# A change to a kernel

A Trainium2 kernel in raw Bass. Each change is traced through the code before it is run; then its result is given, and at the end why.

## The inputs

From the reference program:

~~~python
D_MODEL = 1024
BATCH = 1
SEQ = 256
DEPTH = 2
CTX_LEN = 256
GRID_W = 64
EPS = 1e-6
MLSTM_HEADS = 4
MLSTM_HEAD_DIM = D_MODEL // 8
MLSTM_WIDTH = MLSTM_HEADS * MLSTM_HEAD_DIM
MLSTM_CHUNK = 128
FORGET_BIAS = 4.0
SGU_GROUPS = 4
SGU_WIDTH = D_MODEL // 4
SGU_CHUNK = 128
CONV_WIDTH = D_MODEL // 4
CONV_K = 31
MIX_WIDTH = MLSTM_WIDTH + SGU_WIDTH + CONV_WIDTH
FFN_HIDDEN = int(math.ceil(8 * D_MODEL / 3 / 256)) * 256
Q_OFF = 0
K_OFF = MLSTM_WIDTH
V_OFF = 2 * MLSTM_WIDTH
O_OFF = 3 * MLSTM_WIDTH
GATE_OFF = 4 * MLSTM_WIDTH
SGU_OFF = GATE_OFF + 4 * MLSTM_HEADS
CONV_OFF = SGU_OFF + 2 * SGU_WIDTH
IN_COLS = CONV_OFF + 2 * CONV_WIDTH
HEAD_DIM = 64
N_HEADS = D_MODEL // HEAD_DIM
HEADS_A = N_HEADS // 2
HEADS_B = N_HEADS - HEADS_A
GQA_GROUP = 4
KV_A = HEADS_A // GQA_GROUP
KV_B = HEADS_B // GQA_GROUP
WINDOW = 128
Q_BLOCK = 128
HEADS_C = D_MODEL // (2 * HEAD_DIM)
FFN_HIDDEN_2 = ((8 * D_MODEL // 3 + 255) // 256) * 256
ROPE_THETA = 10000.0
NEG_INF = -1e30
def setup_inputs(seed=0):
    out = dict(first_inputs(seed))
    for name, value in second_inputs(seed + 1).items():
        if name != "x":
            out[name + "_2"] = value
    return out
def setup_inputs(seed=0):
    import zlib
    import numpy as np
    out = dict(_drawn_inputs(seed))
    spreads = {}
    factors = {'norm1_g': 5.265,
     'mlstm_g': 8.0,
     'sgu_ln_g': 8.0,
     'sgu_ln_b': 8.0,
     'sgu_b': 8.0,
     'conv_b': 8.0,
     'conv_ln_g': 8.0,
     'conv_ln_b': 8.0,
     'norm2_g': 6.511,
     'final_g': 2.76,
     'norm_mix_w_2': 8.0,
     'norm_ffn_w_2': 6.717,
     'ev_qn_a_2': 8.0,
     'ev_kn_a_2': 8.0,
     'ev_qn_b_2': 8.0,
     'ev_kn_b_2': 8.0,
     'ev_sink_a_2': 8.0,
     'od_qn_2': 8.0,
     'od_kn_2': 8.0,
     'od_lq1_2': 64.0,
     'od_lk1_2': 64.0,
     'od_lq2_2': 4.819,
     'od_lk2_2': 53.261,
     'od_subln_2': 64.0}
    for name, (base, spread) in spreads.items():
        noise = np.random.default_rng([zlib.crc32(name.encode()), seed]).standard_normal(out[name].shape)
        drawn = base * np.exp(spread * noise) if base else spread * noise
        out[name] = __import__('jax').numpy.asarray(drawn.astype(out[name].dtype))
    for name, factor in factors.items():
        out[name] = (out[name] * factor).astype(out[name].dtype)
    return out
~~~

## The kernel

This version passes the check below. Parts that the changes do not touch are left out, as marked.

~~~python
import math
import numpy as np
import concourse.bass as bass
from concourse import mybir
from concourse.alu_op_type import AluOpType as ALU
F32 = mybir.dt.float32
F32R = mybir.dt.float32r
ACT = mybir.ActivationFunctionType
AX = mybir.AxisListType
P = 128
D = 1024
KD = D // P
SEQ = 256
TOK = 2 * SEQ
TC = TOK // P
X, C = slice(0, SEQ), slice(SEQ, TOK)
EPS = 1e-6
GRID_W = 64
# ... lines 19 to 30 left out
B_MOD, N1, N2 = 0, 48, 56
B_QKVO, B_SC, M_G, SL_G, SL_B, C_B, CL_G, CL_B, B_GATE = 64, 80, 88, 92, 94, 96, 98, 100, 102
QN_A, KN_A, QN_B, KN_B, SUB, SINK = 64, 65, 66, 67, 68, 69
FINAL_G = 32
G_TAB, CW_TAB, L_TAB = 0, 1, (2, 3, 4, 5)
# ... lines 36 to 40 left out
GROUPS, PAIRS, LINKS = 4, 6, 6
ODD_TILES = tuple(8 * part + 2 * i + t for i in range(4) for part in (1, 0, 2) for t in range(2))
ODD_NORMED = tuple(e for e in range(24) if ODD_TILES[e] < 16)
STEPS = ((2, 3, 0, 1), (3, 2, 1, 0))
# ... lines 45 to 51 stand in the diff
        self.sem, self.begin, n = nc.alloc_semaphore(name), {}, 0
        for part, count in parts:
            self.begin[part] = n
            self.begin[part, "end"] = n = n + count
    def at(self, part, i):
        return self.sem, self.begin[part] + i + 1
    def end(self, part):
        return self.sem, self.begin[part, "end"]
# ... lines 60 to 63 left out
class Plan:
# ... lines 65 to 70 left out
    def items(self):
        A = self.A
        self.item, self.proj, self.outp, self.gu, self.down = [], {}, {}, {}, {}
        def add(*a):
            self.item.append(Item(*a))
            return len(self.item) - 1
        for L in range(4):
# ... lines 78 to 97 left out
    def schedule(self):
        self.mod_steps, self.mod_turn, self.mod_end = {}, {}, {}
# ... lines 100 to 102 left out
        for L, down0, down1 in ((0, range(0, 8, 2), range(6)), (2, (0, 4), ())):
            if L == 2:
                places += [(("mlstm", 1, e), self.proj[1][-1]) for e in range(1, 9)]
                places += [(("proj", 2, e), self.proj[2][e // 2]) for e in range(4, 12)]
            places += [(("hidden", L, f), self.gu[L, f // 2][1]) for f in range(12)]
            places += [(("down", L, 0, f), self.down[L, 0][f]) for f in down0]
            places += [(("hidden", L, f), self.gu[L, f // 2][1]) for f in range(12, 22)]
            places += [(("down", L, 1, f), self.down[L, 1][f]) for f in down1]
        assert len(places) == 4 * 3 * KD
# ... lines 112 to 118 stand in the diff
        turns = [("proj", 0, 13), ("proj", 0, 23), ("hidden", 0, 8), ("down", 0, 0, 7), ("hidden", 0, 20), ("down", 0, 1, 6),
                 ("mlstm", 1, 9), ("out", 2, 0), ("hidden", 2, 8), ("hidden", 2, 14), ("down", 2, 1, 0)]
        for third, place in enumerate(turns):
            self.mod_turn[place] = third + 1
    def memory(self):
        nc = self.nc
        def sb(name, *shape):
            return nc.alloc_sbuf_tensor(name, list(shape), F32)
        self.ident, self.mean_d, self.mean_c = sb("ident", P, P), sb("mean_over_d", P, P), sb("mean_over_256", P, P)
# ... lines 128 to 130 left out
        self.eps = sb("eps", P, 1)
        self.zrow, self.orow = sb("zeros_row", 64, P), sb("ones_row", 64, P)
        self.xT = sb("xT", P, KD, TOK)
        self.ring = sb("weight_slots", P, SLOTS, SLOT)
        self.w_high = nc.alloc_sbuf_tensor("weights_high", [P, 2, SLOT], F32R)
        self.w_low = nc.alloc_sbuf_tensor("weights_low", [P, 2, SLOT], F32R)
        self.cols = sb("parameter_columns", P, 6, P)
        self.mods = sb("modulation", P, 4, 2, 48)
# ... lines 139 to 144 stand in the diff
        self.side = sb("modulation_slots", P, SIDES, THIRD)
        self.decay = sb("state_decay", P, 2, TC, HEADS)
        self.carried_m, self.minus_end_m = sb("carried_maximum", 64, 5), sb("minus_maximum_at_end", 64, 4)
        at = nc.alloc_sbuf_tensor_at
        room = nc.sbuf_base + (-nc.sbuf_base) % 64
        sb("rows_of_a_block", P, 4 * (2 * P + P) + 2 * KD * 16 + 16)
# ... lines 151 to 166 left out
        self.scr = at("scratch", [P, SCR], F32, offset=scr_at)
        self.h_high = at("input_high", [P, KD, TOK], F32R, offset=scr_at + 2048 * 4)
        self.h_low = at("input_low", [P, KD, TOK], F32R, offset=scr_at + (2048 + KD * TOK) * 4)
        self.bank = [nc.alloc_psum_tensor(f"bank{b}", [P, 512], F32) for b in range(8)]
# ... lines 171 to 220 left out
    def column(self, table, at, n=1):
        return self.cols[:, table, at:at + n]
    def even_key(self, a, kv, half):
        ps = slice(64 * half, 64 * half + 64)
# ... lines 225 to 232 stand in the diff
    def signals(self):
        nc = self.nc
        def S(name, *parts):
            return Signal(nc, name, parts)
        layers = range(4)
        self.vectors_in, self.columns_in = S("conditions_loaded", (0, 16)), S("columns_loaded", (0, 32))
        self.inputs_in = [nc.alloc_semaphore(f"input_{name}_loaded") for name in ("x", "ctx")]
        self.tables_in, self.context_in = S("tables_loaded", (0, 11 * 16)), S("next_context_loaded", (0, 16))
        self.slot_filled = [nc.alloc_semaphore(f"weight_slot_filled{s}") for s in range(SLOTS)]
        self.side_filled = [nc.alloc_semaphore(f"modulation_slot_filled{s}") for s in range(SIDES)]
# ... lines 243 to 254 stand in the diff
        self.first_squared = S("first_squares_made", *((p, KD) for p in halves))
        self.squared = S("squares_made", *((p, KD * kinds[p]) for p in order))
        self.square_joined, self.square_added = S("squares_joined", *((p, (KD - 2) * n) for p, n in kinds.items())), S(
            "squares_added", *kinds.items())
        self.final_var = S("final_variances", (0, 2))
        self.root = S("rstd_steps", *((p, 2) for p in [
            "first", ("out", 0), ("ffn", 0), ("out", 1), "context", ("ffn", 1), "final", ("out", 2), ("ffn", 2), ("out", 3)]))
        normed = [x for L in layers for x in (
            (("mix", L), 16), (("ffn", L), KD * (N_OUT[L] // SEQ)))]
        self.norm_t, self.norm_high, self.norm_low = S("inputs_scaled", *normed), S("inputs_high", *normed), S("inputs_low", *normed)
# ... lines 265 to 317 left out
def sync_program(m, sp):
    def step(s):
        third, k = divmod(s, KD)
# ... lines 321 to 326 stand in the diff
        it = m.item[g]
        if g >= SLOTS:
            sp.wait_ge(*m.low_made.at(0, 2 * (g - SLOTS) + 1))
        s = g % SLOTS
        sp.dma_start(m.ring[:, s, 0:it.k * it.c].rearrange("p (k c) -> p k c", k=it.k), it.src).then_inc(m.slot_filled[s], 16)
# ... lines 332 to 345 stand in the diff
def pool_program(m, pool):
    yT = m.yT
    def join_squares(place, t, squared, kinds=1):
        for k in range(1, KD - 1):
            for q in range(kinds):
                i, n = kinds * k + q, kinds * (k - 2) + q
                o = m.sq_sum[:, q, t]
                pool.wait_ge(*squared.at(place, i))
                if k > 1:
                    pool.wait_ge(*m.square_joined.at(place, n))
                pool.tensor_tensor(o, yT[:, 2 + q, t] if k == 1 else o, yT[:, 2 + i % 4, t], ALU.add).then_inc(m.square_joined.sem, 1)
    for half, t in enumerate((X, C)):
        join_squares(("first", half), t, m.first_squared)
    for L in range(4):
        n = slice(0, N_OUT[L])
        if L < 2:
            pool.wait_ge(*m.tile_done.at(0, m.item[m.proj[L][-1]].last_tile))
# ... lines 363 to 369 left out
def tensor_program(m, pe):
    bank, ident, xT, yT, big = m.bank, m.ident, m.xT, m.yT, m.big
    h_high, h_low = m.h_high, m.h_low
    def mm(o, w, r, start, stop, shared=False):
        return pe.matmul(o, w, r, start=start, stop=stop, skip_group_check=shared)
    def mm3(o, w, x, start, stop):
        mm(o, w[0], x[0], start, False)
        mm(o, w[0], x[1], False, False)
        return mm(o, w[1], x[0], False, stop)
    def turn(o, a):
        return pe.transpose(o, a, ident[0:a.shape[0], 0:a.shape[0]])
    def weights(g, half):
        pe.wait_ge(*m.low_made.at(0, 2 * g + half))
    def mod_step(s):
        third, k = divmod(s, KD)
        pe.wait_ge(m.side_filled[s % SIDES], 16 * (s // SIDES + 1))
# ... lines 386 to 402 stand in the diff
        for s in m.mod_steps.get(place, ()):
            mod_step(s)
    def add_squares(place, t, squared=m.squared, banks=(7,)):
        n = len(banks)
        pe.wait_ge(*m.square_joined.end(place))
        for q, b in enumerate(banks):
            mm(bank[b][:, t], m.mean_d[:, :], m.sq_sum[:, q, t], True, False)
        for q, b in enumerate(banks):
            i = n * (KD - 1) + q
            pe.wait_ge(*squared.at(place, i))
            mm(bank[b][:, t], m.mean_d[:, :], yT[:, 2 + i % 4, t], False, True).then_inc(m.square_added.sem, 1)
# ... lines 414 to 421 stand in the diff
                pe.wait_ge(*ready(k))
            hi, lo = m.parts(items[j])
            for t in range(2):
                c = slice(t * P, (t + 1) * P)
                i = mm3(bank[place(j, t)][:, 0:n[j]], (hi[:, k, c], lo[:, k, c]), (h_high[:, k, 0:n[j]], h_low[:, k, 0:n[j]]), k == 0,
                        k == KD - 1)
# ... lines 428 to 434 stand in the diff
        g, t = m.proj[L][e // 2], e % 2
        hi, lo = m.parts(g)
        c = slice(t * P, (t + 1) * P)
        pe.wait_ge(*m.projected.at(L, e - 4 if e in (4, 5) else e - banks))
        for k in range(KD):
            if t == 0 and k in (0, KD // 2):
                weights(g, k // (KD // 2))
            i = mm3(bank[e % banks][:, 0:n], (hi[:, k, c], lo[:, k, c]), (h_high[:, k, 0:n], h_low[:, k, 0:n]), k == 0, k == KD - 1)
        i.then_inc(m.tile_done.sem, 1)
        modulate("proj", L, e)
# ... lines 445 to 455 stand in the diff
        for e in range(16):
            projected_tile(L, 8 + e, TOK if 4 <= e < 12 else n)
            if e == 7:
                gate_columns(L)
            elif e == 8:
                decays(L)
            elif 9 <= e <= 10:
# ... lines 463 to 479 left out
    def layer_norm_sums(L, which, part, n):
# ... lines 481 to 492 left out
        else:
            for j in range(2):
                pe.wait_ge(*m.ln_s.at(L, 6 * which + j))
# ... lines 496 to 586 left out
    def mixer_out(L):
        n = N_OUT[L]
        per = n // SEQ
# ... lines 590 to 605 left out
    def hidden(L, pairs):
        n = N_OUT[L]
        per = n // SEQ
# ... lines 609 to 630 left out
    def down(L, part):
        n, nk, tile0 = N_OUT[L], (12, 10)[part], 12 * part
        per = n // SEQ
# ... lines 634 to 692 left out
        for half in range(2):
# ... lines 694 to 714 left out
        for half in range(2):
# ... lines 716 to 730 left out
    def even_product(s):
# ... lines 732 to 735 left out
        first, last = i in (0, 4), i in (3, 5)
# ... lines 737 to 739 left out
        for half in range(2):
            o = slice(64 * half, 64 * half + 64)
            mm(num[o, :], m.ev_v[:, a, c, 64 * kv:64 * kv + 64], m.PT[:, s % 3, half, :], first, last, shared=True)
        for half in range(2):
# ... lines 744 to 773 left out
                    pe.wait_ge(*m.rotated.at(L, 3 * (2 + (e - 7) // 3) + 2))
                even_scores(0, e - 7)
    def even_mixer(L):
# ... lines 777 to 783 stand in the diff
        n = GROUPS * LINKS
        for s in range(n + 1):
            g, i = divmod(s, LINKS)
# ... lines 787 to 803 left out
    def odd_head_sums(i):
# ... lines 805 to 808 left out
        mm(bank[5 + i % 2][:, 0:n], m.halves[:, :], m.od_sq[:, i % 2, 0:n], True, True).then_inc(m.head_sum.sem, 1)
    def odd_swap(i):
# ... lines 811 to 813 left out
        mm(bank[7][:, X], m.swap[:, :], big[:, ODD_TILES[ODD_NORMED[i]], X], True, True).then_inc(m.swapped.sem, 1)
# ... lines 815 to 856 left out
    def odd_sum(h):
# ... lines 858 to 860 left out
        mm(bank[5 + 2 * (h % 2)][:, :], m.mean_d[:, :], m.od_pre[h % 2], True, True).then_inc(m.odd_sum.sem, 1)
    def sub_mean(h):
# ... lines 863 to 866 left out
        mm(bank[2][q:q + 32, 0:SEQ], m.mean_d[:, 0:32], m.sub_sq[:, h % 2, :], True, True).then_inc(m.sub_mean.sem, 1)
# ... lines 868 to 904 left out
    def odd_mixer(L):
# ... lines 906 to 910 left out
        for s in range(20):
# ... lines 912 to 926 left out
                    pe.wait_ge(*m.odd_low.end(0))
                sub_mean((s - 5) // 2)
            if s in (13, 15):
# ... lines 930 to 943 stand in the diff
        mixer_out(L)
        feed_forward(L)
    even_mixer(2)
# ... lines 947 to 951 left out
def vector_program(m, dve):
    bank, xT, yT, big, cols, rs = m.bank, m.xT, m.yT, m.big, m.cols, m.rs
    tt, ts, stt, column = dve.tensor_tensor, dve.tensor_scalar, dve.scalar_tensor_tensor, m.column
    def muladd(o, a, s, b, op0=ALU.mult, op1=ALU.add):
        return stt(out=o, in0=a, scalar=s, in1=b, op0=op0, op1=op1)
# ... lines 957 to 963 left out
    def next_weights(g):
        if g + 1 < len(m.item):
            low_weights(g + 1)
    def coming_weights(L, e):
        if e in (0, 2):
            next_weights(m.proj[L][1 + e // 2])
        elif e >= 6 and e % 2 == 0:
# ... lines 971 to 986 stand in the diff
    def normed(which, L, n, place, second, also=None, halves=range(1, 2)):
        part, per = (("mix", "ffn")[which], L), n // SEQ
# ... lines 989 to 995 stand in the diff
            dve.wait_ge(*m.norm_high.at(part, i))
            muladd(m.h_low[:, k, t], m.t_[:, k % 2, t], m.mods[:, L, v, 24 * which + k:24 * which + k + 1],
                   m.h_high[:, k, t].bitcast(F32), ALU.add, ALU.subtract).then_inc(m.norm_low.sem, 1)
        for i in range(KD * per):
            k, v = i // per, i % per
# ... lines 1001 to 1006 stand in the diff
            if i == 2 * per - 1:
                low_weights(second, halves)
        for i in range((KD - 1) * per, KD * per):
            low(i)
    def rest_of_parameters():
        dve.wait_ge(*m.tables_in.end(0))
        dve.wait_ge(*m.columns_in.end(0))
# ... lines 1014 to 1017 left out
        for n in range(2):
# ... lines 1019 to 1022 left out
            dve.tensor_reduce(m.lams[:, n:n + 1], m.lamv[:, 4, :], AX.X, ALU.add).then_inc(m.params_v.sem, 1)
# ... lines 1024 to 1027 left out
    def gate_weights(L):
        dve.memset(m.gate_w, 0.0).then_inc(m.gate_w_set.sem, 1)
        dve.wait_ge(*m.gate_w_set.at(L, 0))
        dve.wait_ge(*m.tables_in.end(0))
# ... lines 1032 to 1038 left out
    def log_forget(L):
        dve.wait_ge(*m.gate_act.end(L))
        muladd(m.lf, m.lf, 0.0, m.r2[0:64, :], ALU.min, ALU.subtract).then_inc(m.gate_row.sem, 1)
        dve.memset(m.carried_m[:, 0:1], 0.0).then_inc(m.gate_row.sem, 1)
    def cumulated(L, chunks):
        if chunks[0] == 0:
            dve.wait_ge(*m.gate_row.at(L, 0))
        for c in chunks:
            for d in range(2):
                dve.tensor_tensor_scan(span(m.b_, c, d), m.orow[32 * d:32 * d + 32, :], span(m.lf, c, d), 0.0, ALU.mult,
                                       ALU.add).then_inc(m.gate_row.sem, 1)
    def maxima(L, steps):
# ... lines 1051 to 1054 left out
        for s in steps:
            if s:
                dve.wait_ge(*m.gate_row.at(L, 11 + 6 * s - 1))
            for d in range(2):
# ... lines 1059 to 1065 left out
                tt(m.carried_m[p_, s + 1:s + 2], m.M_[p_, end:end + 1], m.b_[p_, end:end + 1], ALU.add).then_inc(m.gate_row.sem, 1)
        if steps[-1] == 3:
            tt(m.r2[0:64, :], m.b_, m.M_, ALU.add).then_inc(m.gate_row.sem, 1)
# ... lines 1069 to 1075 left out
    def layer_norm(L, which, part, n):
        x = m.co if which else big[:, SV_T:SV_T + 2, :]
        gain = column(L_TAB[L], (SL_G, CL_G)[which], 2)
        if part == 0:
            dve.wait_ge(*m.ln_mean.at(L, which))
            for j in range(2):
                tt(x[:, j, 0:n], x[:, j, 0:n], bank[6][:, 0:n], ALU.subtract).then_inc(m.ln_v.sem, 1)
        else:
            dve.wait_ge(*m.ln_s.at(L, 6 * which + 3))
            for j in range(2):
                muladd(x[:, j, 0:n], x[:, j, 0:n], gain[:, j:j + 1], m.ln_r[:, 0:n], ALU.mult, ALU.mult).then_inc(m.ln_v.sem, 1)
    def spatial_gating(L, j, n):
# ... lines 1088 to 1090 left out
        tt(y_.rearrange("p (c q) -> p c q", c=nch), ps.rearrange("p (c q) -> p c q", c=nch),
           m.sgu_bb[:, L, j, :].unsqueeze(1).to_broadcast([P, nch, P]), ALU.add).then_inc(m.sgu_out.sem, 1)
        dve.wait_ge(*m.sgu_out.at(L, 2 * j))
        tt(y_, y_, big[:, U_T + j, 0:n], ALU.mult).then_inc(m.sgu_out.sem, 1)
    def conv_taps(L):
# ... lines 1096 to 1098 left out
        rows = SEQ // GRID_W
# ... lines 1100 to 1108 left out
        out, n, before = [], 2, [1] * len(chains_)
# ... lines 1110 to 1125 left out
        for o, i_, t, before, at in taps:
# ... lines 1127 to 1165 left out
    def mlstm(L):
# ... lines 1167 to 1201 left out
        def output_of(e, h, d):
# ... lines 1203 to 1224 left out
            else:
                tt(m.hb[:, 0:nch, :], num, rb, ALU.mult).then_inc(m.normal.sem, 1)
                dve.wait_ge(*m.normal.at(L, 3 * h + 1))
                tt(Hh, Hh, m.hb[:, 0:nch, :], ALU.add).then_inc(m.normal.sem, 1)
# ... lines 1229 to 1242 left out
        dve.tensor_reduce(m.post_ms[:, 0:N], m.post_sq[:, 0:N, :], AX.X, ALU.add).then_inc(m.post_v.sem, 1)
        dve.wait_ge(*m.post_s.end(L))
        tt(Hv, Hv, m.post_ms[:, 0:N].unsqueeze(2).to_broadcast([P, N, HD]), ALU.mult).then_inc(m.post_v.sem, 1)
        for j in range(HEADS):
            dve.wait_ge(*m.post_turned.at(L, j))
            muladd(yT[:, j, 0:n], bank[j][:, 0:n], column(L_TAB[L], M_G + j), big[:, O_T + j, 0:n], ALU.mult, ALU.mult).then_inc(m.y_made.sem, 1)
# ... lines 1249 to 1253 left out
    def add_gated(part, f, b, L, gate, n):
        for v in range(n // SEQ):
            t = slice(v * SEQ, (v + 1) * SEQ)
# ... lines 1257 to 1263 stand in the diff
                next_weights(g)
            dve.wait_ge(*m.tile_done.at(0, m.item[g].first_tile + e % 2))
            add_gated(("out", L), e, bank[e % 4], L, 16, n)
            modulate("out", L, e)
            if e == KD - 2 and L in (0, 2):
                gains(L, 1)
        low_weights(m.gu[L, 0][1], range(1))
    def hidden(L, pairs):
        n = N_OUT[L]
        for p in pairs:
# ... lines 1274 to 1277 left out
            for t in range(2):
# ... lines 1279 to 1281 left out
                dve.wait_ge(*m.tile_done.at(0, m.item[up].first_tile + t))
# ... lines 1283 to 1286 left out
    def down(L, part):
        for f in range(KD):
            g = m.down[L, part][f]
            next_weights(g)
            dve.wait_ge(*m.tile_done.at(0, m.item[g].last_tile))
            add_gated(("down", L, part), f, bank[f % 4], L, 40, N_OUT[L])
            modulate("down", L, part, f)
            if part and f == KD - 2 and L < 3:
                gains(L + 1, 0)
                if L == 1:
                    dve.wait_ge(*m.gains.at(2, 0))
                    tt(m.coef[:, 0, 0, :], m.coef[:, 0, 0, :], column(G_TAB, FINAL_G, KD), ALU.mult).then_inc(m.gains.sem, 1)
# ... lines 1299 to 1311 left out
    def even_scaled(i, L=2):
# ... lines 1313 to 1315 left out
        muladd(big[:, tile, :], big[:, tile, :], gain, m.ev_r[:, i % 3, :], ALU.mult, ALU.mult).then_inc(m.head_scaled.sem, 1)
    def even_rotated(i, L=2):
        xx, t1 = big[:, EVEN_TILES[EVEN_NORMED[i]], X], m.ev_t1[:, i % 2, :]
        dve.wait_ge(*m.swapped.at(L, i))
        tt(t1, bank[7][:, X], m.sin[:, :], ALU.mult).then_inc(m.rotated.sem, 1)
        tt(xx, xx, m.cos[:, :], ALU.mult).then_inc(m.rotated.sem, 1)
        dve.wait_ge(*m.rotated.at(L, 3 * i + 1))
        tt(xx, xx, t1, ALU.add).then_inc(m.rotated.sem, 1)
# ... lines 1324 to 1328 left out
        for half in range(2):
# ... lines 1330 to 1336 left out
    def even_shift(g):
# ... lines 1338 to 1341 left out
        if a == 0:
            sinks = m.nsinks[:, 4 * kv:4 * kv + 4].unsqueeze(1).to_broadcast([P, TC, 4])
            muladd(m.least, m.maxima, -1.0, sinks, ALU.mult, ALU.min).then_inc(m.even_shift.sem, 1)
# ... lines 1345 to 1347 left out
        dve.tensor_copy(m.shift.rearrange("p b (r j) -> p b r j", r=4)[:, :, :, 0:4],
                        m.least.unsqueeze(2).to_broadcast([P, TC, 4, 4])).then_inc(m.even_shift.sem, 1)
# ... lines 1350 to 1359 left out
    def even_cut(n, L=2):
# ... lines 1361 to 1384 left out
    def even_mixer(L):
# ... lines 1386 to 1393 left out
        for at in (0, 64):
            rows = slice(at, at + 36)
# ... lines 1396 to 1417 left out
    def odd_scaled(i, L=3):
# ... lines 1419 to 1423 left out
    def odd_rotated(i, L=3):
# ... lines 1425 to 1465 left out
    def odd_joined(h):
# ... lines 1467 to 1469 left out
        muladd(m.od_o[:, h, :], m.od_rec[:, C], m.lams[:, 5:6], m.od_rec[:, X]).then_inc(m.odd_join.sem, 1)
# ... lines 1471 to 1473 left out
    def sub_norm(b):
# ... lines 1475 to 1479 left out
        ts(ok, ps, 3.4028235e38 * 2.0 ** -80 / D, 2.0 ** -40, ALU.is_le, ALU.mult).then_inc(m.sub_v.sem, 1)
        ts(ms, ps, D / P, EPS * 2.0 ** -80, ALU.mult, ALU.add).then_inc(m.sub_v.sem, 1)
# ... lines 1482 to 1487 left out
    def odd_normalised(u, L=3):
# ... lines 1489 to 1493 left out
        for h in (2 * u, 2 * u + 1):
            dve.wait_ge(*m.y_high.at(L, h))
            tt(m.h_low[:, h, X], m.od_o[:, h, :], m.h_high[:, h, X].bitcast(F32), ALU.subtract).then_inc(m.y_low.sem, 1)
# ... lines 1497 to 1514 left out
    def odd_mixer(L):
        normed(0, L, TOK, ("ffn", 2), m.proj[L][1])
        dve.memset(m.od_shift, 0.0).then_inc(m.odd_set.sem, 1)
        ts(m.lams[:, 6:7], column(L_TAB[L], SUB), 1.0 - LAM_INIT, None, ALU.mult).then_inc(m.odd_set.sem, 1)
# ... lines 1519 to 1541 left out
    for t, value in ((m.mean_d, 1.0 / D), (m.mean_c, 1.0 / 256), (m.eps, EPS), (m.zrow, 0.0), (m.orow, 1.0), (m.cvec, 0.0),
                     (m.evac_scale, 1.0)):
        dve.memset(t[tuple([slice(None)] * len(t.shape))], value).then_inc(m.consts.sem, 1)
    dve.wait_ge(*m.consts.at(0, 6))
    dve.memset(m.evac_scale[:, K_T:K_T + 4], HD ** -0.5).then_inc(m.consts.sem, 1)
    for half, t in enumerate((X, C)):
        dve.wait_ge(m.inputs_in[half], 16)
        for k in range(KD):
            if k >= 4:
                dve.wait_ge(*m.square_joined.at(("first", half), max(0, k - 5)))
# ... lines 1552 to 1559 stand in the diff
        cut_y(L)
        mixer_out(L)
        feed_forward(L)
    even_mixer(2)
# ... lines 1564 to 1568 left out
def scalar_program(m, act):
    bank, xT, yT, big, cols, rs = m.bank, m.xT, m.yT, m.big, m.cols, m.rs
    F, column = act.activation, m.column
    def ln_exp_tables():
        act.preload_act_table_set("natural_log_exp_and_others")
    def high_weights(g, halves=range(2)):
# ... lines 1575 to 1577 left out
        if g >= 2:
            act.wait_ge(*m.tile_done.at(0, m.item[g - 2].last_tile))
        for q in halves:
            c = slice(q * w // 2, (q + 1) * w // 2)
            F(m.w_high[:, g % 2, c], m.ring[:, g % SLOTS, c], ACT.Copy).then_inc(m.high_made.sem, 1)
    def next_weights(g):
        if g + 1 < len(m.item):
            high_weights(g + 1)
    def condition(blk):
        for v in range(2):
            F(m.cvec[:, :, v], column(G_TAB, 16 * blk + 8 * v, KD), ACT.Silu).then_inc(m.conditions.sem, 1)
    def modulate(*place):
        if place not in m.mod_end:
# ... lines 1591 to 1597 stand in the diff
        if k >= 4:
            act.wait_ge(*m.square_joined.at(place, max(0, k - 5)))
        F(yT[:, 2 + k % 4, t], xT[:, k, t], ACT.Square).then_inc(m.squared.sem, 1)
    def two_squares(f):
        for q in range(2):
# ... lines 1603 to 1605 left out
            F(yT[:, 2 + i % 4, X], xT[:, f, X], ACT.Square, scale=column(G_TAB, FINAL_G + f) if q else 1.0).then_inc(m.squared.sem, 1)
    def final_roots():
        act.wait_ge(*m.final_var.end(0))
        F(rs[:, X], rs[:, X], ACT.Ln).then_inc(m.root.sem, 1)
        act.wait_ge(*m.root.at(("ffn", 1), 0))
        F(rs[:, X], rs[:, X], ACT.Exp, scale=-0.5).then_inc(m.root.sem, 1)
    def final_root():
        F(m.final_r, bank[7][:, X], ACT.Ln, bias=m.eps[:, :]).then_inc(m.root.sem, 1)
        act.wait_ge(*m.root.at("final", 0))
        F(m.final_r, m.final_r, ACT.Exp, scale=-0.5).then_inc(m.root.sem, 1)
    def rstd(place, t, b=7):
        if place != "first":
            act.wait_ge(*m.square_added.end(place))
        F(rs[:, t], bank[b][:, t], ACT.Ln, bias=m.eps[:, :]).then_inc(m.root.sem, 1)
        act.wait_ge(*m.root.at(place, 0))
        F(rs[:, t], rs[:, t], ACT.Exp, scale=-0.5).then_inc(m.root.sem, 1)
# ... lines 1622 to 1633 stand in the diff
            if i == per - 1:
                high_weights(second, halves)
    def gate_activations(L):
        ln_exp_tables()
        g_, a, bias = m.r1[0:64, :], m.r2[0:64, :], column(L_TAB[L], B_GATE)
        act.wait_ge(*m.gates_done.end(L))
        F(g_, bank[7][0:64, :], ACT.Identity, bias=bias[0:64, :]).then_inc(m.gate_act.sem, 1)
        F(m.lf, bank[7][64:P, :], ACT.Identity, bias=bias[64:P, :]).then_inc(m.gate_act.sem, 1)
# ... lines 1642 to 1644 left out
        F(a, a, ACT.Exp, scale=-1.0).then_inc(m.gate_act.sem, 1)
        act.wait_ge(*m.gate_act.at(L, 3))
        F(a, a, ACT.Ln, bias=m.orow[:, 0:1]).then_inc(m.gate_act.sem, 1)
    def row_exponents(L, steps):
# ... lines 1649 to 1651 left out
        for s in steps:
            for d in range(2):
                c = STEPS[d][s]
                p_, t, q_ = slice(32 * d, 32 * d + 32), slice(c * P, (c + 1) * P), slice(64 + 32 * d, 96 + 32 * d)
                F(m.r1[q_, t], m.M_[p_, t], ACT.Exp, scale=-1.0, bias=m.carried_m[p_, s:s + 1]).then_inc(m.row_exp.sem, 1)
                F(m.r2[q_, t], m.r1[p_, t], ACT.Exp, scale=1.0, bias=m.minus_end_m[p_, s:s + 1]).then_inc(m.row_exp.sem, 1)
# ... lines 1658 to 1661 left out
    def layer_norm(L, which, part, n):
# ... lines 1663 to 1665 left out
        if part == 0:
            for j in range(2):
                act.wait_ge(*m.ln_v.at(L, 4 * which + j))
                F(sq[:, j, 0:n], x[:, j, 0:n], ACT.Square).then_inc(m.ln_s.sem, 1)
        elif part == 1:
            ln_exp_tables()
            act.wait_ge(*m.ln_var.at(L, which))
            F(m.ln_r[:, 0:n], bank[7][:, 0:n], ACT.Ln, bias=m.eps[:, :]).then_inc(m.ln_s.sem, 1)
            act.wait_ge(*m.ln_s.at(L, base + 2))
            F(m.ln_r[:, 0:n], m.ln_r[:, 0:n], ACT.Exp, scale=-0.5).then_inc(m.ln_s.sem, 1)
        else:
            bias = column(L_TAB[L], (SL_B, CL_B)[which], 2)
            for j in range(2):
                act.wait_ge(*m.ln_v.at(L, 4 * which + 2 + j))
                o = yT[:, 6 + j, 0:n] if which else x[:, j, 0:n]
                F(o, x[:, j, 0:n], ACT.Silu if which else ACT.Identity, bias=bias[:, j:j + 1]).then_inc(m.ln_s.sem, 1)
    def sgu_tokens(L, j, n):
        nch = n // P
        act.wait_ge(*m.sgu_turned.at(L, j))
        F(m.sgu_tm[:, j, 0:nch, :], bank[6][:, 0:n].rearrange("p (c q) -> p c q", c=nch), ACT.Copy).then_inc(m.sgu_tokens.sem, 1)
    def projected_tile(L, e, f, o, n, banks=4, **k):
        act.wait_ge(*m.tile_done.at(0, m.item[m.proj[L][e // 2]].first_tile + e % 2))
        F(o, bank[e if e < 4 else e % banks][:, 0:n], f, **k).then_inc(m.projected.sem, 1)
    def mlstm_projection(L):
        n, tab = N_OUT[L], L_TAB[L]
        normed(0, L, TOK, m.proj[L][1], range(2) if L == 0 else range(1, 2))
        if L == 1:
            act.wait_ge(*m.norm_low.end(("mix", 1)))
            act.dma_start(xT[:, :, C], m.A["p_ctx_2"]).then_inc(m.context_in.sem, 16)
        for e in range(24):
            if e < 8:
# ... lines 1697 to 1704 left out
                elif e == 3:
                    act.wait_ge(*m.gate_w_set.at(L, 4))
                    F(m.gate_high[:, :, :], m.gate_w, ACT.Copy).then_inc(m.gate_w_high.sem, 1)
# ... lines 1708 to 1750 left out
        F(ms, ms, ACT.Ln, bias=m.eps[:, :], scale=1.0 / HD).then_inc(m.post_s.sem, 1)
        act.wait_ge(*m.post_s.at(L, 4))
        F(ms, ms, ACT.Exp, scale=-0.5).then_inc(m.post_s.sem, 1)
# ... lines 1754 to 1793 left out
    def down(L, part, after=None):
# ... lines 1795 to 1821 left out
    def even_root(i, L=2):
# ... lines 1823 to 1828 left out
        F(r, r, ACT.Exp, scale=-0.5).then_inc(m.head_root.sem, 1)
    def spread_keys(a, L=2):
        act.wait_ge(*m.rotated.at(L, 3 * a + 2))
        for half in range(2):
# ... lines 1833 to 1838 left out
        for half in range(2):
            F(m.PT[:, s % 3, half, :], bank[half][:, :], ACT.Exp, scale=SCALE).then_inc(m.even_exp.sem, 1)
    def even_shift_rows(g):
        act.wait_ge(*m.even_turned.at(0, g))
        F(m.shift_rows[:, g % 2, :], bank[2][:, :], ACT.Copy).then_inc(m.shift_high.sem, 1)
        if g < 2:
            F(m.sink_rows[0:4, g, :], bank[2][0:4, :], ACT.Exp, scale=SCALE,
              bias=column(L_TAB[2], SINK + g)[0:4]).then_inc(m.even_sink.sem, 1)
# ... lines 1847 to 1853 left out
        F(m.rec, m.rec, ACT.Exp, scale=-1.0).then_inc(m.even_rec.sem, 1)
    def even_cut(n, L=2):
# ... lines 1856 to 1891 left out
    def odd_root(i, L=3):
# ... lines 1893 to 1897 left out
        F(r, bank[5 + i % 2][:, 0:n], ACT.Ln, bias=m.eps[:, :]).then_inc(m.head_root.sem, 1)
        act.wait_ge(*m.head_root.at(L, 2 * i))
        F(r, r, ACT.Exp, scale=-0.5).then_inc(m.head_root.sem, 1)
    def odd_shift_rows(i):
        act.wait_ge(*m.odd_turned.at(0, i))
        F(m.odd_rows[:, i, :], bank[2][:, X], ACT.Copy).then_inc(m.odd_high.sem, 1)
# ... lines 1904 to 1926 left out
    def odd_reciprocal(h):
# ... lines 1928 to 1930 left out
        F(m.od_rec, bank[5 + 2 * (h % 2)][:, :], ACT.Ln, scale=float(D)).then_inc(m.odd_rec.sem, 1)
        act.wait_ge(*m.odd_rec.at(0, 2 * h))
        F(m.od_rec, m.od_rec, ACT.Exp, scale=-1.0).then_inc(m.odd_rec.sem, 1)
# ... lines 1934 to 1941 left out
    def odd_cut(u):
        for h in (2 * u, 2 * u + 1):
            act.wait_ge(*m.odd_y.at(0, h))
            F(m.h_high[:, h, X], m.od_o[:, h, :], ACT.Copy).then_inc(m.y_high.sem, 1)
# ... lines 1946 to 1966 left out
    act.dma_start(cols[:, 0, :], m.A["p_columns"][:, 0, :]).then_inc(m.vectors_in.sem, 16)
    act.dma_start(xT[:, :, X], m.A["p_x"]).then_inc(m.inputs_in[0], 16)
    act.wait_ge(*m.vectors_in.end(0))
    act.wait_ge(*m.consts.at(0, 5))
    condition(0)
    act.dma_start(xT[:, :, C], m.A["p_ctx"]).then_inc(m.inputs_in[1], 16)
    act.dma_start(m.ident[:, :], m.A["k_ident"]).then_inc(m.columns_in.sem, 16)
    act.dma_start(cols[:, 1:6, :], m.A["p_columns"][:, 1:6, :]).then_inc(m.columns_in.sem, 16)
    ln_exp_tables()
    act.wait_ge(*m.square_added.end(("first", 0)))
# ... lines 1977 to 1983 stand in the diff
        cut_y(L)
        mixer_out(L)
        feed_forward(L)
# ... lines 1987 to 2025 left out
def packed(inputs):
    i = inputs
    f = np.float32
    rows = np.zeros((6, P, P), f)
# ... lines 2030 to 2032 left out
    for at, a in ((0, i["c"]), (8, i["c_ctx"]), (16, i["c_2"]), (24, i["c_ctx_2"]), (FINAL_G, i["final_g"])):
# ... lines 2034 to 2037 left out
        for at, a in ((B_MOD, i["b_mod"]), (N1, i["norm1_g"]), (N2, i["norm2_g"]), (M_G, i["mlstm_g"]), (SL_G, i["sgu_ln_g"]),
                      (SL_B, i["sgu_ln_b"]), (C_B, i["conv_b"]), (CL_G, i["conv_ln_g"]), (CL_B, i["conv_ln_b"])):
# ... lines 2040 to 2045 left out
        for at, a in ((B_MOD, i["mod_b_2"]), (N1, i["norm_mix_w_2"]), (N2, i["norm_ffn_w_2"])):
            put(t, at, a[l])
    for t, at, a in ((4, QN_A, "ev_qn_a_2"), (4, KN_A, "ev_kn_a_2"), (4, QN_B, "ev_qn_b_2"), (4, KN_B, "ev_kn_b_2"),
                     (5, QN_A, "od_qn_2"), (5, KN_A, "od_kn_2")):
# ... lines 2050 to 2078 left out
~~~

## The check

Each version is built for the chip and then run in the instruction-level simulator with its race detector on. The run must end, and the outputs must be finite and agree with the reference within bounds. A version can fail by a data race, a semaphore race, a deadlock, NaN or inf, wrong values, a read of memory that it has not written, or a refusal by the build. The simulator fills memory that was never written with NaN and refuses most reads of bytes that still belong to an earlier tile. The race detector takes semaphore waits and drains, with what follows from them, as order. Queue order serves between TensorE's matmuls and transposes, except in the row-tile case below; on another engine it does not order a compute instruction's write after an earlier compute instruction's read, whatever the distance. It also counts as data races, when nothing orders them, two engines on one PSUM bank and 32-partition quadrant, reads included; two matmuls from different row tiles of one tiling mode into one bank and quadrant; and two Pool instructions in which different Q7 cores both read or both write the same 16 partitions, the cores being counted from each operand's start partition. A wait on an engine's compute instruction covers its earlier compute instructions. Most reads of SBUF or PSUM bytes last written under another tensor's name are refused, padding included.

## Change 1, to the kernel above

~~~diff
--- before.py
+++ after.py
@@ -45,7 +45,9 @@
 G_, W_, E_, KW_ = (0, 0), (0, 64), (1, 0), (1, 64)
 FIRST = tuple((j, k) for k in range(KD) for j, k in (((0, k), (1, k // 2)) if k % 2 == 0 else ((0, k),))) + tuple(
     (1, k) for k in range(KD // 2, KD))
+FIRST_LOADED = tuple((j, k) for k in range(KD - 2) for j in range(2)) + ((0, KD - 2), (0, KD - 1), (1, KD - 2), (1, KD - 1))
 THIRD = 2048
+PAIRS_OF_ROWS = KD // 2
 SIDES = 2
 class Signal:
     def __init__(self, nc, name, parts):
@@ -112,7 +114,7 @@
         for s, (place, g) in enumerate(places):
             self.mod_steps.setdefault(place, []).append(s)
             if s + SIDES < len(places) and s + SIDES >= KD:
-                before = g + 6 if g >= 0 else 2
+                before = g + 6 if g >= 0 else 3
                 self.load_before.setdefault(before, []).append(s + SIDES)
             if s % KD == KD - 1:
                 self.mod_end[place] = s // KD
@@ -139,6 +141,7 @@
         self.coef = sb("norm_gains", P, 2, 2, KD)
         self.cvec = sb("condition_vectors", P, KD, 32)
         self.evac_scale = sb("projection_scales", P, 16)
+        self.summed = sb("sum_of_parts", P, 2)
         self.sinks, self.nsinks = sb("sinks", P, 8), sb("minus_sinks", P, 8)
         self.lams = sb("lambda", P, 8)
         self.rs = sb("rstd", P, TOK)
@@ -225,8 +228,10 @@
         return self.big[ps, (4, 10)[a], :] if half == kv else self.kd[ps, a, :]
     def mod_bank(self, third):
         return self.bank[(4, 5, 4, 5, 4, 5, 4, 4, 4, 5, 4, 5)[third]]
-    def mod_rows(self, third):
-        return self.scr[:, 0:TOK] if third == 0 else self.rs[:, :]
+    def pair_rows(self, i):
+        return self.scr[:, i % 2 * TOK:(i % 2 + 1) * TOK]
+    def third_at(self, third):
+        return third + PAIRS_OF_ROWS - 1
     def parts(self, g):
         it = self.item[g]
         return [w[:, g % 2, 0:it.k * it.c].rearrange("p (k c) -> p k c", k=it.k) for w in (self.w_high, self.w_low)]
@@ -243,12 +248,13 @@
         self.stored = nc.alloc_semaphore("stored")
         self.high_made, self.low_made = S("weight_halves_high", (0, 2 * len(self.item))), S("weight_halves_low", (0, 2 * len(self.item)))
         self.tile_done = S("weight_tile_multiplied", (0, self.item[-1].last_tile + 1))
-        self.consts, self.conditions = S("constants_set", (0, 8)), S("conditions_activated", (0, 4))
+        self.consts, self.conditions = S("constants_set", (0, 9)), S("conditions_activated", (0, 4))
         self.params_v, self.lam_exp = S("parameters_derived", (0, 9)), S("lambda_exponents", (0, 2))
-        self.stepped, self.mod_out, self.mod_turned = S("modulation_steps_multiplied", (0, 96)), S("modulation_rows_out", (0, 12)), S(
-            "modulation_turned", (0, 12))
-        self.biased, self.gains = S("modulation_thirds_biased", *((l, 3) for l in layers)), S(
-            "norm_gains_made", (0, 4), (1, 4), (2, 5), (3, 4))
+        n = 11 + PAIRS_OF_ROWS
+        self.stepped, self.mod_out, self.mod_turned = S("modulation_steps_multiplied", (0, 96)), S("modulation_rows_out", (0, n)), S(
+            "modulation_turned", (0, n))
+        self.biased, self.gains = S("modulation_biased", (0, n)), S(
+            "norm_gains_made", (0, 2 + 2 * PAIRS_OF_ROWS), (1, 4), (2, 5), (3, 4))
         halves = [("first", half) for half in range(2)]
         order = [("out", 0), ("ffn", 0), ("out", 1), "context", ("ffn", 1), ("out", 2), ("ffn", 2), ("out", 3)]
         kinds = {p: 2 if p == ("ffn", 1) else 1 for p in halves + order}
@@ -321,6 +327,11 @@
         w = (m.A["w_mod"], m.A["mod_w_2"])[third // 6][third // 3 % 2]
         if s >= SIDES:
             sp.wait_ge(*m.stepped.at(0, s - SIDES))
+        if third == 0:
+            at = D * (s % 2) + 256 * (s // 2)
+            sp.dma_start(m.side[:, s % SIDES, :].rearrange("p (k c) -> p k c", k=KD),
+                         w[:, at:at + 256].rearrange("(k p) c -> p k c", p=P)).then_inc(m.side_filled[s % SIDES], 16)
+            return
         at = THIRD * (third % 3)
         sp.dma_start(m.side[:, s % SIDES, :], w[k * P:(k + 1) * P, at:at + THIRD]).then_inc(m.side_filled[s % SIDES], 16)
     def weights(g):
@@ -332,14 +343,15 @@
     for s in range(SIDES):
         step(s)
     weights(0)
+    weights(1)
     for s in range(SIDES, KD):
         step(s)
-    weights(1)
+    weights(2)
     for dst, name in ((m.gate_raw, "p_gate_weights"), (m.lamv[:, 0:4, :], "p_lambda_vectors"), (m.sinks, "p_sinks"),
                       (m.sgu_wT, "p_sgu_wT"), (m.sgu_bb, "p_sgu_bias_rows"), (m.halves, "k_halves"), (m.swap, "k_swap"),
                       (m.cos, "k_cos"), (m.sin, "k_sin"), (m.blocked, "k_blocked"), (m.window, "k_window")):
         sp.dma_start(dst[tuple([slice(None)] * len(dst.shape))], m.A[name]).then_inc(m.tables_in.sem, 16)
-    for g in range(2, len(m.item)):
+    for g in range(3, len(m.item)):
         for s in m.load_before.get(g, ()):
             step(s)
         weights(g)
@@ -386,17 +398,33 @@
         if k == 0:
             pe.wait_ge(*m.conditions.at(0, 3 if third >= 6 else 1))
             if third >= 2:
-                pe.wait_ge(*m.biased.at(0, third - (1 if third in (7, 8) else 2)))
+                pe.wait_ge(*m.biased.at(0, m.third_at(third - (1 if third in (7, 8) else 2))))
         for j in range(4):
             i = mm(m.mod_bank(third)[32 * j:32 * j + 32, :], m.cvec[:, k, :], m.side[:, s % SIDES, 512 * j:512 * j + 512], k == 0, k == KD - 1)
         i.then_inc(m.stepped.sem, 1)
     def mod_turn(third):
         picked = ident[:, :].rearrange("p (j r) -> p j r", j=4)[:, :, 0:2]
-        rows = m.mod_rows(third)
-        pe.wait_ge(*m.mod_out.at(0, third))
+        pe.wait_ge(*m.mod_out.at(0, m.third_at(third)))
         for c in range(4):
-            i = mm(m.mod_bank(third)[:, 8 * c:8 * c + 8].rearrange("p (j v) -> p j v", j=4), rows[:, c * P:(c + 1) * P], picked, True, True)
+            i = mm(m.mod_bank(third)[:, 8 * c:8 * c + 8].rearrange("p (j v) -> p j v", j=4), m.rs[:, c * P:(c + 1) * P], picked, True, True)
         i.then_inc(m.mod_turned.sem, 1)
+    def first_piece(s):
+        i, what = divmod(s, 2)
+        pe.wait_ge(m.side_filled[s % SIDES], 16 * (s // SIDES + 1))
+        if s == 0:
+            pe.wait_ge(*m.conditions.at(0, 1))
+        elif what == 0 and i >= 2:
+            pe.wait_ge(*m.biased.at(0, i - 2))
+        for k in range(KD):
+            j = k % 4
+            o = mm(bank[4 + i % 2][32 * j:32 * j + 32, 256 * what:256 * what + 256], m.cvec[:, k, :],
+                   m.side[:, s % SIDES, 256 * k:256 * k + 256], k < 4, k >= 4)
+        o.then_inc(m.stepped.sem, 1)
+    def first_turn(i):
+        pe.wait_ge(*m.mod_out.at(0, i))
+        for c in range(4):
+            o = mm(bank[4 + i % 2][:, 2 * c:2 * c + 2], m.pair_rows(i)[:, c * P:(c + 1) * P], m.summed[:, :], True, True)
+        o.then_inc(m.mod_turned.sem, 1)
     def modulate(*place):
         if place in m.mod_turn:
             mod_turn(m.mod_turn[place])
@@ -414,8 +442,15 @@
     def keep_busy(b, n):
         for _ in range(n):
             mm(bank[b][:, 0:P], m.mean_d[:, :], ident[:, :], True, True)
-    def first_tiles(items, n, place, ready):
-        for j, k in FIRST:
+    def loading(k):
+        if k < KD - 2:
+            first_piece(k + 2)
+            if k % 2:
+                first_turn(k // 2 + 1)
+    def first_tiles(items, n, place, ready, first=False):
+        for j, k in FIRST_LOADED if first else FIRST:
+            if first and j == 0:
+                loading(k)
             if k in (0, KD // 2):
                 weights(items[j], k // (KD // 2))
             if j == 0:
@@ -428,7 +463,7 @@
                 if k == KD - 1:
                     i.then_inc(m.tile_done.sem, 1)
     def first_projected(L, n):
-        first_tiles(m.proj[L][0:2], n, lambda j, t: 2 * j + t, lambda k: m.norm_low.at(("mix", L), 2 * k + 1))
+        first_tiles(m.proj[L][0:2], n, lambda j, t: 2 * j + t, lambda k: m.norm_low.at(("mix", L), 2 * k + 1), L == 0)
         for e in range(4):
             modulate("proj", L, e)
     def projected_tile(L, e, n, banks=4):
@@ -445,11 +480,11 @@
     def mlstm_projection(L):
         n = N_OUT[L]
         first_projected(L, (n, n))
-        if L == 0:
-            pe.wait_ge(*m.tables_in.end(0))
         for e in range(4, 8):
             projected_tile(L, e, n)
         pe.wait_ge(*m.gate_w_set.end(L))
+        if L == 0:
+            pe.wait_ge(*m.tables_in.end(0))
         for k in range(KD):
             i = mm3(bank[7][:, :], (m.gate_high[:, k, :], m.gate_low[:, k, :]), (h_high[:, k, :], h_low[:, k, :]), k == 0, k == KD - 1)
         i.then_inc(m.gates_done.sem, 1)
@@ -777,7 +812,7 @@
         even_projection(L)
         pe.wait_ge(*m.projected.end(L))
         pe.wait_ge(*m.even_set.end(0))
-        pe.wait_ge(*m.mod_out.at(0, 8))
+        pe.wait_ge(*m.mod_out.at(0, m.third_at(8)))
         even_turn(0)
         pe.wait_ge(*m.keys_spread.end(L))
         pe.wait_ge(*m.rotated.end(L))
@@ -930,14 +965,14 @@
                 sub_spread((s - 13) // 2)
         for u in (2, 3):
             sub_spread(u)
+    pe.wait_ge(*m.consts.at(0, 7))
+    for s in range(SIDES):
+        first_piece(s)
+    for half, t in enumerate((X, C)):
+        add_squares(("first", half), t, m.first_squared)
+    pe.wait_ge(*m.columns_in.end(0))
     pe.wait_ge(*m.consts.end(0))
-    for k in range(KD):
-        mod_step(k)
-        if k in (4, 6):
-            add_squares(("first", k // 2 - 2), (X, C)[k // 2 - 2], m.first_squared)
-    pe.wait_ge(*m.columns_in.end(0))
-    mod_turn(0)
-    keep_busy(6, 8)
+    first_turn(0)
     for L in range(2):
         mlstm_projection(L)
         mlstm(L)
@@ -971,16 +1006,26 @@
             next_weights(m.proj[L][e // 2])
     def bias(third):
         l4, at = third // 3, 16 * (third % 3)
-        dve.wait_ge(*m.mod_turned.at(0, third))
+        dve.wait_ge(*m.mod_turned.at(0, m.third_at(third)))
         o = m.mods[:, l4, :, at:at + 16].rearrange("p v (j c) -> p c j v", j=4)
         b = cols[:, L_TAB[l4], B_MOD + at:B_MOD + at + 16].rearrange("p (j c) -> p c j", j=4).unsqueeze(3).to_broadcast([P, 4, 4, 2])
         tt(o, m.mod_bank(third)[:, 0:32].rearrange("p (c j v) -> p c j v", c=4, j=4), b, ALU.add).then_inc(m.biased.sem, 1)
     def modulate(*place):
         if place in m.mod_turn:
             bias(m.mod_turn[place])
+    def first_pair(i):
+        r = slice(2 * i, 2 * i + 2)
+        dve.wait_ge(*m.mod_turned.at(0, i))
+        o = m.mods[:, 0, :, 0:16].rearrange("p v (s k) -> p s k v", s=2)[:, :, r, :]
+        b = cols[:, L_TAB[0], B_MOD:B_MOD + 16].rearrange("p (s k) -> p s k", s=2)[:, :, r].unsqueeze(3).to_broadcast([P, 2, 2, 2])
+        tt(o, bank[4 + i % 2][:, 0:8].rearrange("p (s k v) -> p s k v", s=2, k=2), b, ALU.add).then_inc(m.biased.sem, 1)
+        dve.wait_ge(*m.biased.at(0, i))
+        for v in range(2):
+            muladd(m.coef[:, 0, v, r], m.mods[:, 0, v, 8 + 2 * i:10 + 2 * i], 1.0, column(L_TAB[0], N1 + 2 * i, 2), ALU.add,
+                   ALU.mult).then_inc(m.gains.sem, 1)
     def gains(l4, which):
         at, s = ((N1, 8), (N2, 32))[which]
-        dve.wait_ge(*m.biased.at(l4, 2 * which))
+        dve.wait_ge(*m.biased.at(0, m.third_at(3 * l4 + 2 * which)))
         for v in range(2):
             muladd(m.coef[:, which, v, :], m.mods[:, l4, v, s:s + KD], 1.0, column(L_TAB[l4], at, KD), ALU.add,
                    ALU.mult).then_inc(m.gains.sem, 1)
@@ -989,7 +1034,8 @@
         dve.wait_ge(*m.root.at(place, 1))
         if also:
             dve.wait_ge(*m.root.at(also, 1))
-        dve.wait_ge(*m.gains.at(L, 2 * which + (2 if L == 2 else 1)))
+        if L or which:
+            dve.wait_ge(*m.gains.at(L, 2 * which + (2 if L == 2 else 1) if L else 2 * PAIRS_OF_ROWS + 1))
         def low(i):
             k, v = i // per, i % per
             t = slice(v * SEQ, (v + 1) * SEQ)
@@ -1001,6 +1047,9 @@
             t = slice(v * SEQ, (v + 1) * SEQ)
             if k >= 2:
                 dve.wait_ge(*m.norm_low.at(part, i - 2 * per))
+            if L == 0 and which == 0 and i % (2 * per) == 0:
+                first_pair(k // 2)
+                dve.wait_ge(*m.gains.at(0, k + 1))
             muladd(m.t_[:, k % 2, t], xT[:, k, t], m.coef[:, which, v, k:k + 1], rs[:, t], ALU.mult, ALU.mult).then_inc(m.norm_t.sem, 1)
             if i >= per:
                 low(i - per)
@@ -1257,7 +1306,7 @@
             muladd(xT[:, f, t], b[:, t], m.mods[:, L, v, gate + f:gate + f + 1], xT[:, f, t]).then_inc(m.added.sem, 1)
     def mixer_out(L):
         n = N_OUT[L]
-        dve.wait_ge(*m.biased.at(L, 1))
+        dve.wait_ge(*m.biased.at(0, m.third_at(3 * L + 1)))
         for e in range(KD):
             g = m.outp[L][e // 2]
             if e % 2 == 0:
@@ -1552,8 +1601,7 @@
             tt(yT[:, 2 + k % 4, t], xT[:, k, t], xT[:, k, t], ALU.mult).then_inc(m.first_squared.sem, 1)
     low_weights(0)
     dve.wait_ge(*m.columns_in.end(0))
-    bias(0)
-    gains(0, 0)
+    dve.tensor_reduce(m.summed[:, :], m.ident[:, :].rearrange("p (j r) -> p r j", j=4)[:, 0:2, :], AX.X, ALU.add).then_inc(m.consts.sem, 1)
     for L in range(2):
         mlstm_projection(L)
         mlstm(L)
@@ -1591,7 +1639,7 @@
             return
         third = m.mod_end[place]
         act.wait_ge(*m.stepped.at(0, KD * third + KD - 1))
-        F(m.mod_rows(third), m.mod_bank(third)[:, :], ACT.Copy).then_inc(m.mod_out.sem, 1)
+        F(rs[:, :], m.mod_bank(third)[:, :], ACT.Copy).then_inc(m.mod_out.sem, 1)
         if third == 5:
             condition(1)
     def square(place, k, t):
@@ -1622,12 +1670,20 @@
     def coming_weights(L, e):
         if e % 2 and e + 1 < N_TILES[L]:
             next_weights(m.proj[L][(e + 1) // 2])
+    def pair_out(i):
+        act.wait_ge(*m.stepped.at(0, 2 * i + 1))
+        if i >= 2:
+            act.wait_ge(*m.mod_turned.at(0, i - 2))
+        F(m.pair_rows(i), bank[4 + i % 2][:, :], ACT.Copy).then_inc(m.mod_out.sem, 1)
     def normed(which, L, n, second, halves=range(1, 2)):
         part, per = (("mix", "ffn")[which], L), n // SEQ
-        act.wait_ge(*m.biased.at(L, 2 * which))
+        if L or which:
+            act.wait_ge(*m.biased.at(0, m.third_at(3 * L + 2 * which)))
         for i in range(KD * per):
             k, v = i // per, i % per
             t = slice(v * SEQ, (v + 1) * SEQ)
+            if L == 0 and which == 0 and i % (2 * per) == 0:
+                pair_out(k // 2)
             act.wait_ge(*m.norm_t.at(part, i))
             F(m.h_high[:, k, t], m.t_[:, k % 2, t], ACT.Identity,
               bias=m.mods[:, L, v, 24 * which + k:24 * which + k + 1]).then_inc(m.norm_high.sem, 1)
@@ -1977,7 +2033,6 @@
     act.wait_ge(*m.square_added.end(("first", 1)))
     rstd("first", slice(0, TOK))
     high_weights(0)
-    modulate("start", KD - 1)
     for L in range(2):
         mlstm_projection(L)
         mlstm(L)
~~~

### Trace

1. Hunks in order.
- Constants: `FIRST_LOADED` (16 pairs) and `PAIRS_OF_ROWS` = 4.
- `schedule`: `load_before` key 2 becomes 3 when g < 0.
- `memory`: new SBUF tensor `summed` [128, 2].
- `pair_rows` uses `scr` columns 0:512 or 512:1024; `third_at(t)` = t + 3.
- `signals`: `consts` has 9, `mod_out`, `mod_turned` and `biased` have 15, `gains` part 0 has 10.
- SP: third 0 is loaded as 8 pieces of 256 columns; `weights(1)` and `weights(2)` move earlier.
- PE: `first_piece`, `first_turn`, `loading`, a new order in `first_tiles`, `tables_in` moved, a new opening.
- DVE: `first_pair`, a `tensor_reduce` into `summed`, renumbered waits. ACT: `pair_out`, renumbered waits, the start copy dropped.

2. Piece layout. `at = D * (s % 2) + 256 * (s // 2)`: s=0 reads columns 0:256, s=1 reads 1024:1280, s=7 reads 1792:2048. The destination is 8 × 256 = 2048 = `THIRD`, so it fits. In `first_piece(s)`, k=0..3 start quadrants 0..3 and k=4..7 add to them, into columns 256·what. Does the second half's start destroy the first? `first_mm` clears bits for the bank and quadrant, not data (the Trainium skill, PSUM page), and the first half's sums are complete. Both halves together write all 128 × 512 words, so `pair_out` reads nothing unwritten.

3. Summation. `ident[...]rearrange("p (j r) -> p r j", j=4)[:, 0:2, :]` reduced over j gives 1 at rows 32j+v of column v. `first_turn` therefore adds the four partial rows and puts [128, 2] at columns 2c. c=0,1 are shift tiles 2i and 2i+1; c=2,3 are scale tiles. `first_pair` reads columns 0:8 as (s k v) and writes `mods` at 8s + 2i + k for both v. The bias columns have the same index. All three operands are [P,2,2,2], one from PSUM, which VectorE allows. The values agree with the old third.

4. `summed` and `consts`. DVE does 7 memsets, the `evac_scale` memset, then the reduce: 9. The reduce follows `columns_in.end`, so `ident` is present. PE opens on `consts.at(0, 7)`, count 8, and waits for `consts.end` after `add_squares`. Could that cycle? The reduce follows `low_weights(0)`, which needs ACT's `high_weights(0)`, which follows `rstd`, which needs the squares on PE; those come before `consts.end`. It does not cycle.

5. The interleaving, by hand.
- PE (0,0): `loading(0)` runs piece 2, slot 0 at 32, filled after `stepped(0)`. It then waits for `norm_low` 1. DVE i=0 runs `first_pair(0)`, fed by `first_turn(0)` and `pair_out(0)`, which needs pieces 0 and 1. Low 1 comes at DVE i=3.
- PE (1,0) needs item 1. ACT makes its high halves at i=1 and DVE its low ones at i=3, before `first_pair(1)` at i=4. SP issues `weights(1)` before step 2.
- PE (0,1): piece 3, then `first_turn(1)` waits for `pair_out(1)`, at ACT i=4. ACT needs `norm_t` 3, already issued by DVE.
- Middle, (0,3): piece 5 and turn 2. ACT i=8 needs `norm_t` 7; DVE reaches that before `first_pair(2)` at i=8. PE's earlier need, `norm_low` 5, is at DVE i=7.
- Last, (0,5): piece 7 and turn 3. `norm_low` 9 for (0,4) is at i=11, before `first_pair(3)` at i=12. (0,6) and (0,7) load nothing.

Every producer is issued before the blocking wait.

6. Does an early table wait close a cycle? SP sends tables after step 7, which needs `stepped(5)` and hence `norm_low`. A DVE wait on `tables_in` before the first `normed` would now hang. The calls to `rest_of_parameters` and `gate_weights` are in left-out lines. ACT's visible wait for `gate_w_set` is at e == 3, after its `normed`; PE's is after tiles 4 to 7. Nothing printed places the DVE call early.

7. Banks 4 and 5. Piece 4 (bank 4) waits for `biased` 0 and piece 6 (bank 5) for `biased` 1; those DVE reads follow the turn, which follows the ACT copy. `mod_step(8)`, third 1 in bank 5, has no wait, as third >= 2 is required. Does it meet `first_pair(3)` reading bank 5? PE reaches its place only after `ready(7)`, `norm_low` 15, which DVE issues after `first_pair(3)`; a wait on an engine's compute instruction covers its earlier compute instructions. Third 2 waits for `third_at(0)` = 3, the last pair.

8. `scr`. `pair_out(i)` waits for `mod_turned(i-2)`, so PE has read each half before reuse. The copies now run while `normed` is using `m.t_`, `h_high` and `h_low`. The high and low parts start at word 2048 of `scr`, clear of 0:1024. The place of `t_` is in a left-out line, as is that of any other view on words 512:1024; this cannot be settled from the print.

9. Numbers. Pairs give `biased` 0..3 and thirds 1..11 give 4..14, 15 in all. Pair gains: k=0 waits for index 1, k=2 for 3, k=6 for 7, two per pair; the norm2 wait is index 9, the tenth. `gains` waits for third 3·l4 + 2·which, matching old part l4, entry 2·which. ACT's norm bias has no `biased` wait in the first norm of L=0, but `norm_t` is later on DVE than `first_pair`'s waited write. DVE's own read of `mods` follows `biased.at(0, i)`.

10. Loads and tiles. `FIRST_LOADED` holds each (j,k) once, item 0 ending before item 1, so `tile_done` keeps its order. Steps 8 and 9 move to before item 3, waiting for `stepped` 6 and 7; items 0 to 2 are already issued, so the weights of tiles 0 to 5 need nothing later. `stepped` keeps 96 in step order. PE's `tables_in` wait moves behind `gate_w_set`; no printed PE read of a table lies between.

11. Weighing. No printed line yields a failure. The riskiest new access is the bank 5 write by `mod_step(8)`, closed by the wait on `norm_low` through `ready(7)`. What remains is the unseen position of `t_` (a race if it overlaps words 0:1024 of `scr`) and an unseen early table wait (a hang). The forecast is a pass, with those two doubts.

Verdict before the run: it passes the check (chance of passing: 73 in 100).

### Result

The version passed the check. It also gave the right result on a Trainium2 chip.

## Why change 1 passed

A near version deadlocked:

~~~text
DeadlockException: Deadlock detected!
simulate(): machine quiescent with 18 timeline(s) still parked — deadlock:
  core 0 I-102: parked on SemWait { wait: SyncWait { sync_type: semaphore, id: 120, ant_name: Some("modulation_steps_multiplied"), wait_mode: sem_ge_imm, wait_value: Some(9), wait_reg: None }, receive_overhead_ns: 0 }
  core 0 I-1112: parked on SemWait { wait: SyncWait { sync_type: semaphore, id: 110, ant_name: Some("modulation_slot_filled0"), wait_mode: sem_ge_imm, wait_value: Some(80), wait_reg: None }, receive_overhead_ns: 12 }
[cut]
~~~

From that version to this one:

~~~diff
--- before.py
+++ after.py
@@ -115,5 +115,5 @@
             self.mod_steps.setdefault(place, []).append(s)
             if s + SIDES < len(places) and s + SIDES >= KD:
-                before = g + 6 if g >= 0 else 2
+                before = g + 6 if g >= 0 else 3
                 self.load_before.setdefault(before, []).append(s + SIDES)
             if s % KD == KD - 1:
~~~

The easiest place to break was the hand-over of steps 8 and 9 to the queue's main loop. SP now issues `weights(0)`, `weights(1)` and `weights(2)` by hand, and the loop `for g in range(3, len(m.item)):` looks up `m.load_before.get(g, ())` only from key 3 on. Steps filed under key 2 would be silently dropped. `before = g + 6 if g >= 0 else 3` files them under the first key visited.

The near version kept 2, and its message fits that. PE's `mod_step(s)` waits for `16 * (s // SIDES + 1)`; on `modulation_slot_filled0` the value 80 gives s // 2 = 4, so s = 8, whose load was never issued. The other parked wait, on `modulation_steps_multiplied` for 9, is `m.stepped.at(0, s - SIDES)` with s = 10: SP had gone on to step 10, whose wait needs step 8 multiplied. Each waits on the other. That step 8 is filed with g < 0 follows from the two runs, since the diff moves the key of such steps alone; that step 9 is too is likely, as the head of `places` is left out.

The rule comes from the code: a load filed under a key the loop does not visit is not issued. The message names both waits. The deadlock was the simulator's; no run of the near version on a chip is shown. This version ran right on a chip.

The trace in hindsight. The forecast was right. Step 10 touched the deciding place: "Steps 8 and 9 move to before item 3, waiting for `stepped` 6 and 7". It did not set the new key against `range(3, len(m.item))`, nor say that key 2 would be skipped, so the real risk was closed only in part. Step 5 followed the main cyclic waits soundly: low 1 at i=3, turn 2 at (0,3), norm_low 9 at i=11 before `first_pair(3)` at i=12 all recount.



Steps 6 and 8 rested on left-out lines: the place of the DVE table calls and of `t_`. The pass settles both doubts for the check: neither a hang nor a race occurred. Step 10 also took the first steps' places from left-out lines.

To carry over. When a change moves the start of a loop that looks up work by key, check that every key the scheduling code can file under is still visited by the loop.
